# A change to a kernel

A Trainium2 kernel in raw Bass. Each change is traced through the code before it is run; then its result is given, and at the end why.

## The inputs

From the reference program:

~~~python
D_MODEL = 1024
BATCH = 1
SEQ = 128
DEPTH = 2
DEC_BATCH = 1
DEC_SEQ = 512
PAST_LEN = 128
GRID_W = 64
HEAD_DIM = 64
GQA_Q_HEADS = 4
GQA_KV_HEADS = 2
D_GQA_Q = GQA_Q_HEADS * HEAD_DIM
D_GQA_KV = GQA_KV_HEADS * HEAD_DIM
POOL_WINDOWS = (2, 4, 8, 16)
POOL_GROUP_W = 64
D_POOL = POOL_GROUP_W * len(POOL_WINDOWS)
D_CONV = 256
CONV_WIDTH = 31
DIFF_HEADS = 4
D_DIFF = DIFF_HEADS * HEAD_DIM
DIFF_LAMBDA_DIM = HEAD_DIM // 2
D_MIX = D_GQA_Q + D_POOL + D_CONV + D_DIFF
PROJ_SIZES = (D_GQA_Q, D_GQA_KV, D_GQA_KV, D_POOL, 2 * D_CONV, D_DIFF, D_DIFF, D_DIFF)
SPLIT_POINTS = (256, 384, 512, 768, 1280, 1536, 1792)
D_IN_PROJ = 2048
N_EXPERTS = 16
EXPERT_FF = 1024
EC_CAPACITY_FACTOR = 2
N_MOD = 6
Q_BLOCK = 128
ROPE_BASE = 10000.0
EPS = 1e-6
kernel_name = "hybrid_dit_prefix_ctx_step"
F32 = jnp.float32
~~~

The reference program's inputs, by name, type and shape:

~~~text
x_prompt: float32 [1, 128, 1024]
x_sample: float32 [1, 512, 1024]
c: float32 [1, 1024]
cache_gqa_k: float32 [1, 2, 128, 2, 64]
cache_gqa_v: float32 [1, 2, 128, 2, 64]
cache_diff_k: float32 [1, 2, 128, 4, 64]
cache_diff_v: float32 [1, 2, 128, 4, 64]
c_ctx: float32 [1024]
w_mod: float32 [2, 1024, 6144]
b_mod: float32 [2, 6144]
norm1_g: float32 [2, 1024]
w_in: float32 [2, 1024, 2048]
gqa_qn_g: float32 [2, 64]
gqa_kn_g: float32 [2, 64]
pool_w: float32 [2, 4, 64, 64]
pool_scale: float32 [2, 256]
conv_dw_w: float32 [2, 31, 256]
conv_dw_b: float32 [2, 256]
conv_ln_g: float32 [2, 256]
conv_ln_b: float32 [2, 256]
conv_pw_w: float32 [2, 256, 256]
diff_lq1: float32 [2, 32]
diff_lk1: float32 [2, 32]
diff_lq2: float32 [2, 32]
diff_lk2: float32 [2, 32]
diff_subln_g: float32 [2, 64]
w_out: float32 [2, 1024, 1024]
norm2_g: float32 [2, 1024]
router_w: float32 [2, 1024, 16]
exp_w_gate: float32 [2, 16, 1024, 1024]
exp_w_up: float32 [2, 16, 1024, 1024]
exp_w_down: float32 [2, 16, 1024, 1024]
final_g: float32 [1024]
~~~

## The kernel

This version passes the check below. Parts that the changes do not touch are left out, as marked.

~~~python
import concourse.bass as bass
from concourse import mybir
from contextlib import ExitStack
import numpy as np
def backbone_step_kernel(nc, ins, outs):
    F32, U32, BF16 = mybir.dt.float32, mybir.dt.uint32, mybir.dt.bfloat16
    ALU, ACT, AX = mybir.AluOpType, mybir.ActivationFunctionType, mybir.AxisListType
    P = 128
    D = 1024
    LAT, CTX = 512, 128
    TOK = LAT + CTX
    NT = TOK // P
    LT = LAT // P
    KD = D // P
    LAYERS = 2
    EXPERTS = 16
    CAPL, CAPC = 2 * LAT // EXPERTS, 2 * CTX // EXPERTS
    CAP = CAPL + CAPC
    HD = 64
    EPS = 1e-6
    TAPS, PAD = 31, 15
    SEQW = PAD + LAT + PAD + CTX + PAD
    CTX0 = PAD + LAT + PAD
    OUTW = SEQW - 2 * PAD
    ROUNDS = 3 + EXPERTS
    PHASES = 6
    ctx = ExitStack()
    with ctx:
        def sb(name, shape, dt=F32):
            return ctx.enter_context(nc.sbuf_tensor(name, shape, dt))
        def sem(name):
            return ctx.enter_context(nc.semaphore(name))
        ring = sb("ring", [P, 6, 4, D])
        H = sb("H", [P, KD, TOK])
        ident = sb("ident", [P, P])
        mean_w = sb("mean_w", [P, P])
        neghalf = sb("neghalf", [P, 1])
        rope_a = sb("rope_a", [P, LT, 2, HD])
        rope_d = sb("rope_d", [P, LT, 2, HD // 2])
        edge = sb("edge", [P, 2, 2, 8])
# ... lines 41 to 49 stand in the diff
        lamv = sb("lamv", [P, 4, 32])
        lamc = sb("lamc", [P, 2])
        lamw = sb("lamw", [P, 2, 32])
        lams = sb("lams", [P, 8])
# ... lines 54 to 66 stand in the diff
            v = arena[:, at[0]:at[0] + words]
            at[0] += words
            assert at[0] <= ARENA, at[0]
            return v
# ... lines 71 to 73 left out
        stage = carve(2 * 896).rearrange("p (b n) -> p b n", b=2)
        soft = carve(3200)
        Pm = soft[:, 0:1920].rearrange("p (b n) -> p b n", b=3)
# ... lines 77 to 85 stand in the diff
        y = carve(2 * OUTW)
        y3 = y.rearrange("p (i n) -> p i n", i=2)
        wa = carve(SEQW)
        wb = carve(SEQW)
        poolD = carve(2 * OUTW)
        poolD3 = poolD.rearrange("p (i n) -> p i n", i=2)
        sig, tap = wa[:, 0:TOK], wa[:, 0:OUTW]
# ... lines 93 to 99 stand in the diff
        xnb = carve(2 * D).rearrange("p (b n) -> p b n", b=2)
        gated = carve(D)
# ... lines 102 to 120 left out
        PS = ctx.enter_context(nc.psum_tensor("PS", [P, 8, 512], F32))
        flat = PS[:, :, :].rearrange("p b n -> p (b n)")
        def pair(b, n=D):
            return flat[:, b * 512:b * 512 + n]
        x_dram = nc.dram_tensor("x_rows", [TOK, D], F32, kind="Internal").ap()
        xn_dram = nc.dram_tensor("xn_rows", [TOK, D], F32, kind="Internal").ap()
        modg = nc.dram_tensor("mod_gates", [2, 2, D], F32, kind="Internal").ap()
        const_loaded, x_seeded = sem("const_loaded"), sem("x_seeded")
        params_loaded = sem("params_loaded")
        slot_ready = [sem(f"slot_ready{s}") for s in range(6)]
        slot_used = [sem(f"slot_used{s}") for s in range(6)]
        phase_done = sem("phase_done")
        c_turned, silu_c = sem("c_turned"), sem("silu_c")
        tensor_chain = sem("vector_chain")
# ... lines 135 to 141 stand in the diff
        x_loaded = [sem("x_loaded0"), sem("x_loaded1")]
        n_ss, n_rstd, n_xn, n_xT = sem("n_ss"), sem("n_rstd"), sem("n_xn"), sem("n_xT")
# ... lines 144 to 146 left out
        ra_done, rd_done, q_T = sem("ra_done"), sem("rd_done"), sem("q_T")
        f_mm, f_act, f_u = sem("f_mm"), sem("f_act"), sem("f_u")
# ... lines 149 to 157 stand in the diff
        g_loaded = sem("g_loaded")
        xo_loaded = [sem("xo_loaded0"), sem("xo_loaded1")]
# ... lines 160 to 174 left out
        CREDIT = 1
        block = ctx.enter_context(nc.Block())
# ... lines 177 to 198 stand in the diff
                             (rope_a[:, :, :, :], ins["k_rope_a"].rearrange("(t p) a n -> p t a n", p=P)),
                             (rope_d[:, :, :, :], ins["k_rope_d"].rearrange("(t p) a n -> p t a n", p=P)),
# ... lines 201 to 205 left out
                sp.dma_start(dst, src).then_inc(const_loaded, 16)
            def slot_load(l, rnd, s, src):
                sp.wait_ge(slot_used[s], l * ROUNDS + rnd + CREDIT)
                sp.dma_start(ring[:, s, :, :], src.rearrange("(k p) n -> p k n", p=P)).then_inc(slot_ready[s], 16)
# ... lines 210 to 226 left out
        def _(pe):
            mm, tr = nc.tensor.matmul, nc.tensor.transpose
            for s in slot_used:
                pe.sem_inc(s, CREDIT)
# ... lines 231 to 234 left out
            tr(PS[:, 7, 0:16], crow[:, :], ident[0:16, 0:16]).then_inc(c_turned, 1)
            pe.wait_ge(silu_c, 1)
            pe.wait_ge(consts_set, 2)
# ... lines 238 to 269 stand in the diff
                    if uses[0]:
                        pe.wait_ge(b0_evac, 10 * l + uses[0])
# ... lines 272 to 280 left out
                def step_j(l, t):
# ... lines 282 to 287 left out
                    if t == 0:
                        for s in range(4):
                            pe.wait_ge(slot_ready[s], 16 * (l * ROUNDS + 3))
                    for k in range(KD):
                        s, kk = k // 4, k % 4
# ... lines 293 to 310 left out
                def step_f(l, n):
# ... lines 312 to 316 left out
                    s0, c0 = FCHUNK[n]
# ... lines 318 to 333 left out
                for s in range(4):
# ... lines 335 to 351 stand in the diff
                        last = mm(PS[:, b0 + 1, 0:P], lhs, kcT[p0:p0 + kd, cc, :], start=True, stop=True)
# ... lines 353 to 403 stand in the diff
                    mm(PS[:, 2 * i + 1, 0:CTX], pool_w[:, i, :], poolD3[:, i, CTX0 - PAD:OUTW],
                       start=True, stop=True).then_inc(c_mix, 1)
                def channel_mean(b, src, done):
                    for i in range(2):
                        mm(PS[:, b, :], mean_w[:, :], src[:, i, 0:512], start=(i == 0), stop=(i == 1))
# ... lines 409 to 414 stand in the diff
                pe.wait_ge(c_z, 2 * l + 2)
# ... lines 416 to 424 left out
                def project_out(l, t):
                    if t >= 2:
                        pe.wait_ge(o_g, NT * l + t - 1)
                    if t == 0:
                        for s in (4, 5):
                            pe.wait_ge(slot_ready[s], 16 * (l * ROUNDS + 3))
# ... lines 431 to 477 left out
                def expert(l, e, e2, p):
                    done = l * EXPERTS + e
                    rnd = l * ROUNDS + 3 + e
# ... lines 481 to 541 left out
        def _(act):
            do = nc.scalar.activation
            act.sem_inc(e_sil, CREDIT)
# ... lines 545 to 547 left out
            act.dma_start(x_dram[0:LAT, :], ins["x_sample"][0, :, :]).then_inc(x_seeded, 16)
            act.dma_start(x_dram[LAT:TOK, :], ins["x_prompt"][0, :, :]).then_inc(x_seeded, 16)
            act.wait_ge(c_turned, 1)
            do(scT[:, :, :].rearrange("p v j -> p (v j)"), PS[:, 7, 0:16], ACT.Silu).then_inc(silu_c, 1)
            act.wait_ge(x_seeded, 32)
            act.wait_ge(consts_set, 2)
# ... lines 554 to 565 stand in the diff
                    load(lamv[:, i, :], ins[name][bass.ds(l, 1), :].to_broadcast([P, 32]))
                load(lamc[:, :], ins["k_lam"][bass.ds(l, 1), :].to_broadcast([P, 2]))
                load(router[:, :, :], ins["router_w"][l, :, :].rearrange("(k p) e -> p k e", p=P))
                for g in range(4):
                    r0 = HD * (g % 2)
# ... lines 571 to 575 left out
                load(cv[:, P:384], ins["cache_diff_v"][0, l, :, :, :].rearrange("t h d -> t (h d)"))
                act.wait_ge(lam_sums, l + 1)
# ... lines 578 to 587 stand in the diff
                        act.wait_ge(n_xT, NT * l + t - 1)
                    act.dma_start(xt[t % 2], x_dram[t * P:(t + 1) * P, :]).then_inc(x_loaded[t % 2], 16)
                def squares(l, t):
# ... lines 591 to 593 left out
                    do(junk, xt[t % 2], ACT.Square, accum_out=stat[:, t:t + 1]).then_inc(n_ss, 1)
# ... lines 595 to 601 left out
                def step_j(l, t):
# ... lines 603 to 607 left out
                    do(qsq, PS[:, b0, 0:384], ACT.Square).then_inc(p_sq, 1)
# ... lines 609 to 616 left out
                def step_f(l, n):
                    if n in (3, 5):
                        return
                    src = pair(2 + 2 * (n % 3), TOK)
# ... lines 621 to 624 left out
                    else:
                        if n == 4:
                            act.wait_ge(f_u, 2 * l + 1)
                        do(sig, src, ACT.Sigmoid).then_inc(f_act, 1)
# ... lines 629 to 647 left out
                for name, src in (("state_gqa_k", stage[:, 0, 256:384]), ("state_gqa_v", vA[:, LT, :]),
                                  ("state_diff_k", stage[:, 0, 640:896]), ("state_diff_v", vD[:, LT, :])):
                    act.dma_start(outs[name][0, l, :, :, :].rearrange("t h d -> t (h d)"), src)\
# ... lines 651 to 695 stand in the diff
                    do(H[:, chunk, :], src, ACT.Copy, scale=scale).then_inc(done, 1)
                for i in range(2):
                    act.wait_ge(c_mix, 2 * l + i + 1)
                    take_mix(i, pair(2 * i, TOK), 2 + i, c_mixe, scale=pT[:, 16 + i:17 + i])
# ... lines 700 to 705 stand in the diff
                       scale=pT[:, 20 + i:21 + i]).then_inc(c_z, 1)
# ... lines 707 to 710 left out
                for v in range(2):
                    act.dma_start(gb1[:, v, :], modg[v:v + 1, 0, :].to_broadcast([P, D])).then_inc(g_loaded, 16)
                act.dma_start(g2b[0:CAPL, :], modg[0:1, 1, :].to_broadcast([CAPL, D])).then_inc(g_loaded, 16)
                act.dma_start(g2b[CAPL:CAP, :], modg[1:2, 1, :].to_broadcast([CAPC, D])).then_inc(g_loaded, 16)
# ... lines 715 to 720 left out
                for t in range(NT):
# ... lines 722 to 724 left out
                    do(junk2, xo[:, t % 2, :], ACT.Square, accum_out=stat[:, 16 + t:17 + t]).then_inc(o_ss, 1)
# ... lines 726 to 744 left out
                def take_rows(l, n):
                    for part, turned in ((0, e_X0), (1, e_X1)):
                        act.wait_ge(turned, 17 * l + n + 1)
                        for j in range(4):
                            jj = 4 * part + j
                            for v, c0, c1 in ((0, 0, CAPL), (1, CAPL, CAP)):
                                last = do(xeT[:, jj, c0:c1], PS[:, 6 + part, j * CAP + c0:j * CAP + c1],
                                          ACT.Identity, bias=modB[:, 1, v, jj:jj + 1],
                                          scale=modA[:, 1, v, jj:jj + 1])
# ... lines 754 to 783 left out
        def _(dve):
            V = nc.vector
            dve.sem_inc(e_hid, CREDIT)
            dve.sem_inc(e_y, CREDIT)
            chain = [0, 0]
            def link(ins_, bare=False):
                chain[0] += 1
                ins_.then_inc(tensor_chain, 1)
                if bare:
                    wait_apart(dve, tensor_chain, chain[1] + chain[0])
                else:
                    dve.wait_ge(tensor_chain, chain[1] + chain[0])
# ... lines 796 to 798 left out
            def heads(ap, n):
                return ap.rearrange("p (h d) -> p h d", h=n)
            with dve.Fori(0, LAYERS) as l:
                chain[0], chain[1] = 0, l * V_LINKS
                dve.wait_ge(params_loaded, 16 * N_PARAMS * (l + 1))
                link(V.tensor_tensor(lamw[:, :, :], lamv[:, 0:4:2, :], lamv[:, 1:4:2, :], ALU.mult))
                V.tensor_reduce(lams[:, 0:2], lamw[:, :, :], AX.X, ALU.add).then_inc(lam_sums, 1)
                V.tensor_scalar(subg[:, :], head_g[:, 2, :], lamc[:, 1:2], None, ALU.mult)
# ... lines 807 to 826 stand in the diff
                    dve.wait_ge(n_rstd, NT * l + t + 1)
                    V.tensor_scalar(xt[t % 2], xt[t % 2], stat[:, 24 + t:25 + t], None, ALU.mult).then_inc(n_xn, 1)
# ... lines 829 to 836 left out
                def step_j(l, t):
# ... lines 838 to 840 left out
                    V.tensor_reduce(stat[:, 32:38], heads(qsq, 6), AX.X, ALU.add).then_inc(p_ms, 1)
# ... lines 842 to 875 left out
                def step_f(l, n):
# ... lines 877 to 879 left out
                    src = pair(2 + 2 * (n % 3), TOK)
# ... lines 881 to 883 left out
                    V.tensor_tensor(u[:, i, CTX0:CTX0 + CTX], src[:, LAT:TOK], sig[:, LAT:TOK],
                                    ALU.mult).then_inc(f_u, 1)
                normalise(l, 0)
                normalise(l, 1)
                for kind, n in ORDER:
# ... lines 889 to 896 left out
                    elif kind == "f":
# ... lines 898 to 966 stand in the diff
                dve.wait_ge(g_loaded, 64 * (l + 1))
                def residual(l, t):
                    dve.wait_ge(o_mm, NT * l + t + 1)
                    V.tensor_tensor(gated, pair(2 * (t % 2)), gb1[:, 0 if t < LT else 1, :],
                                    ALU.mult).then_inc(o_g, 1)
                    dve.wait_ge(o_g, NT * l + t + 1)
                    dve.wait_ge(xo_loaded[t % 2], 16 * parity_count(l, t))
                    V.tensor_tensor(xo[:, t % 2, :], xo[:, t % 2, :], gated, ALU.add).then_inc(o_x, 1)
                residual(l, 0)
                for t in range(NT):
# ... lines 977 to 980 left out
                    V.tensor_scalar(xnb[:, t % 2, :], xo[:, t % 2, :], stat[:, 24 + t:25 + t], None,
                                    ALU.mult).then_inc(o_xn, 1)
# ... lines 983 to 1020 left out
                def expert(l, e, p):
                    done = l * EXPERTS + e
                    rnd = l * ROUNDS + 3 + e
# ... lines 1024 to 1054 left out
        def _(pool):
            G = nc.gpsimd
            pool.sem_inc(rows_added, CREDIT)
            chain = [0, 0]
            def reach(semaphore, value):
                wait_apart(pool, semaphore, value)
            def link(ins_):
                chain[0] += 1
                ins_.then_inc(pool_chain, 1)
                reach(pool_chain, chain[1] + chain[0])
# ... lines 1065 to 1067 left out
            def rsqrt_mean(out, sums, n, count, done):
                link(G.tensor_scalar(out, sums, 1.0 / count, EPS, ALU.mult, ALU.add))
                G.tensor_tensor(out, out, neghalf[:, :].to_broadcast([P, n]), ALU.pow).then_inc(done, 1)
# ... lines 1071 to 1073 left out
            with pool.Fori(0, LAYERS) as l:
# ... lines 1075 to 1112 left out
                for i in range(2):
# ... lines 1114 to 1126 left out
                    for c0, n in ((0, LAT), (CTX0 - PAD, CTX)):
                        for side in range(2):
                            c = c0 + side * (n - 8)
                            ends = poolD3[:, i, c:c + 8]
# ... lines 1131 to 1150 stand in the diff
                    rsqrt_mean(stat[:, 24 + t:25 + t], stat[:, 16 + t:17 + t], 1, D, o_r)
                finish_phase(l, 5)
# ... lines 1153 to 1158 left out
                def expert(l, e, p):
# ... lines 1160 to 1164 left out
                    pool.indirect_dma_start(x_dram[:, :], bass.IndirectOffsetOnAxis(ap=idxc[0:CAP, p:p + 1], axis=0),
                                            yb[0:CAP, :], None, compute_op=ALU.add).then_inc(e_scat, 16)
# ... lines 1167 to 1171 left out
                finish_phase(l, 6)
            assert chain[0] == G_LINKS, ("G_LINKS", chain[0])
# ... lines 1174 to 1181 stand in the diff
_BANK_USES = [step for step in ORDER if step[0] in "xq"]
XUSE = {n: i for i, (kind, n) in enumerate(_BANK_USES) if kind == "x"}
FCHUNK = ((0, 512), (0, 640), (2, 0), (0, 768), (2, 128), (0, 896))
# ... lines 1185 to 1210 left out
def kernel(**inputs):
# ... lines 1212 to 1214 left out
    arrays, ins, outs = {}, {}, {}
    for name, a in {**inputs, **shape_constants()}.items():
        a = np.ascontiguousarray(a)
        arrays[f"in_{name}"] = a
        ins[name] = nc.dram_tensor(f"in_{name}", a.shape, mybir.dt.from_np(a.dtype), kind="ExternalInput").ap()
    for name, shape in _OUTS.items():
        outs[name] = nc.dram_tensor(f"out_{name}", shape, mybir.dt.float32, kind="ExternalOutput").ap()
# ... lines 1222 to 1224 left out
~~~

## The check

Each version is built for the chip and then run in the instruction-level simulator with its race detector on. The run must end, and the outputs must be finite and agree with the reference within bounds. A version can fail by a data race, a semaphore race, a deadlock, NaN or inf, wrong values, a read of memory that it has not written, or a refusal by the build. The simulator fills memory that was never written with NaN and refuses most reads of bytes that still belong to an earlier tile. The race detector takes semaphore waits and drains, with what follows from them, as order. Queue order serves between TensorE's matmuls and transposes, except in the row-tile case below; on another engine it does not order a compute instruction's write after an earlier compute instruction's read, whatever the distance. It also counts as data races, when nothing orders them, two engines on one PSUM bank and 32-partition quadrant, reads included; two matmuls from different row tiles of one tiling mode into one bank and quadrant; and two Pool instructions in which different Q7 cores both read or both write the same 16 partitions, the cores being counted from each operand's start partition. A wait on an engine's compute instruction covers its earlier compute instructions. Most reads of SBUF or PSUM bytes last written under another tensor's name are refused, padding included.

## Change 1, to the kernel above

~~~diff
--- before.py
+++ after.py
@@ -41,9 +41,8 @@
         invw = sb("invw", [P, 2])
         crow = sb("crow", [16, P])
         scT = sb("scT", [P, 2, KD])
-        prow = sb("prow", [24, P])
-        pT = sb("pT", [P, 24])
-        cwrow = sb("cwrow", [TAPS, 2 * P])
+        pT = sb("pT", [P, 72])
+        mod = sb("mod", [P, 6, KD, 2])
         cwT = sb("cwT", [P, 2, 32])
         head_g = sb("head_g", [P, 3, HD])
         subg = sb("subg", [P, HD])
@@ -54,13 +53,12 @@
         router = sb("router", [P, KD, EXPERTS])
         pool_w = sb("pool_w", [P, 2, P])
         conv_pw = sb("conv_pw", [P, 2, 2 * P])
-        ck = sb("ck", [P, 384])
         cv = sb("cv", [P, 384])
         kcT = sb("kcT", [P, 3, P])
         modA = sb("modA", [P, 2, 2, KD])
         modB = sb("modB", [P, 2, 2, KD])
-        stat = sb("stat", [P, 72])
-        ARENA = 19146
+        stat = sb("stat", [P, 112])
+        ARENA = 18890
         arena = sb("arena", [P, ARENA])
         at = [0]
         def carve(words):
@@ -77,9 +75,11 @@
         PT = soft[:, 1920:3200].rearrange("p (b n) -> p b n", b=2)
         ra1, ra2, rd1, rd2 = soft[:, 0:384], soft[:, 384:768], soft[:, 768:1280], soft[:, 1280:1792]
         qsq = soft[:, 1792:2176]
-        osq = stage[:, 1, 0:256]
+        ck, prow, cwrow = soft[:, 0:384], soft[0:72, 384:384 + P], soft[0:TAPS, 512:768]
+        gate_cols, gate_rows = soft[:, 768:800], soft[0:32, 800:800 + P]
+        o_raw = stage[:, 1, 0:768]
         o_tok = carve(512)
-        o_raw = carve(512)
+        osq = carve(256)
         junk = o_tok.bitcast(BF16)
         poolT = carve(2 * SEQW).rearrange("p (i n) -> p i n", i=2)
         u = carve(2 * SEQW).rearrange("p (i n) -> p i n", i=2)
@@ -93,7 +93,6 @@
         ysq = poolT.rearrange("p i n -> p (i n)")[:, 0:2 * OUTW].rearrange("p (i n) -> p i n", i=2)
         rstd_y = wb[:, 0:OUTW]
         xt = [poolD[:, 0:D], y[:, 0:D]]
-        modrow = arena[0:2, 0:6 * D]
         at[0] = 0
         gb1 = carve(2 * D).rearrange("p (v n) -> p v n", v=2)
         xo = carve(2 * D).rearrange("p (b n) -> p b n", b=2)
@@ -135,7 +134,8 @@
         pool_chain = sem("pool_chain")
         consts_set = sem("consts_set")
         waits_passed = sem("waits_passed")
-        mod_evac, mod_turned = sem("mod_evac"), sem("mod_turned")
+        mod_done, params_turned = sem("mod_done"), sem("params_turned")
+        gates_picked, gates_turned, gates_taken = sem("gates_picked"), sem("gates_turned"), sem("gates_taken")
         kc_turned = sem("kc_turned")
         gates_saved = sem("gates_saved")
         lam_sums, lam_exps = sem("lam_sums"), sem("lam_exps")
@@ -149,9 +149,10 @@
         pads_zero = sem("pads_zero")
         state_saved = sem("state_saved")
         t_scores, t_max, t_exp = sem("t_scores"), sem("t_max"), sem("t_exp")
-        t_comb, t_pT, t_pt, t_pv = sem("t_comb"), sem("t_pT"), sem("t_pt"), sem("t_pv")
-        t_od, t_dss, t_dr, t_otok = sem("t_od"), sem("t_dss"), sem("t_dr"), sem("t_otok")
+        t_pT, t_pt, t_pv, t_taken = sem("t_pT"), sem("t_pt"), sem("t_pv"), sem("t_taken")
+        t_dss, t_dr, t_otok = sem("t_dss"), sem("t_dr"), sem("t_otok")
         t_oT, t_oTe = sem("t_oT"), sem("t_oTe")
+        c_y = sem("c_y")
         c_mix, c_mean, c_yc, c_sq, c_var = sem("c_mix"), sem("c_mean"), sem("c_yc"), sem("c_sq"), sem("c_var")
         c_vs, c_rs, c_yn, c_z, c_pw, c_mixe = (sem("c_vs"), sem("c_rs"), sem("c_yn"), sem("c_z"), sem("c_pw"),
                                                sem("c_mixe"))
@@ -177,22 +178,21 @@
         def wait_apart(eng, semaphore, value):
             eng.wait_ge(semaphore, value)
             eng.sem_inc(waits_passed, 1)
-        N_PARAMS = 27
+        N_PARAMS = 26
         N_CONST = 8
         X_LOADS = (3, 2)
-        MAPS, UNITS = 12, 8
-        STEPS = NT * UNITS
+        MAPS = 12
+        NM = NT * MAPS
+        OUT_AT = 15
+        DVE_TAPS = 16
         def parity_count(l, t):
             return l * X_LOADS[t % 2] + t // 2 + 1
-        def head(uu):
-            t, r = divmod(uu, UNITS)
-            return t, r < 4, r % 4, t * MAPS + (r if r < 4 else 4 + 2 * (r - 4))
-        def maps_of(uu):
-            t, gqa, h, n = head(uu)
-            return [n] if gqa else [n, n + 1]
-        def unit_of(n):
+        def score_map(n):
             t, r = divmod(n, MAPS)
-            return t * UNITS + (r if r < 4 else 4 + (r - 4) // 2)
+            return (t, True, r, 0) if r < 4 else (t, False, (r - 4) // 2, r % 2)
+        def out_slot(n):
+            t, gqa, h, m = score_map(n)
+            return h if gqa else 4 + 4 * m + h
         @block.sync
         def _(sp):
             for dst, src in ((ident[:, :], ins["k_ident"]),
@@ -238,32 +238,27 @@
             with pe.Fori(0, LAYERS) as l:
                 for b in range(6):
                     rnd, m = divmod(b, 3)
-                    if b >= 2:
-                        pe.wait_ge(mod_evac, 6 * l + b - 1)
                     for h in range(2):
                         pe.wait_ge(slot_ready[2 * m + h], 16 * (l * ROUNDS + rnd + 1))
-                        for kk in range(4):
-                            k = 4 * h + kk
-                            for c in range(2):
-                                last = mm(PS[0:2, 2 * (b % 2) + c, :], scT[:, :, k],
-                                          ring[:, 2 * m + h, kk, c * 512:(c + 1) * 512],
-                                          start=(k == 0), stop=(k == KD - 1))
-                        last.then_inc(slot_used[2 * m + h], 1)
-                pe.wait_ge(params_loaded, 16 * N_PARAMS * (l + 1))
-                for i in range(3):
-                    last = tr(PS[:, 7, i * P:(i + 1) * P], ck[:, i * P:(i + 1) * P], ident[:, :])
-                last.then_inc(kc_turned, 1)
-                tr(PS[:, 4, 64:88], prow[:, :], ident[0:24, 0:24])
-                for i in range(2):
-                    tr(PS[:, 4, 96 + 32 * i:96 + 32 * i + TAPS], cwrow[:, i * P:(i + 1) * P],
-                       ident[0:TAPS, 0:TAPS])
-                wait_apart(pe, mod_evac, 6 * l + 6)
-                for bi, b in enumerate((0, 1, 3, 4)):
                     for j in range(KD):
-                        c0 = 2 * (bi * KD + j)
-                        last = tr(PS[:, 4, c0:c0 + 2], modrow[:, b * D + j * P:b * D + (j + 1) * P],
-                                  ident[0:2, 0:2])
-                last.then_inc(mod_turned, 1)
+                        for k in range(KD):
+                            c0 = 2 * (b * KD + j)
+                            last = mm(PS[:, 4, c0:c0 + 2], ring[:, 2 * m + k // 4, k % 4, j * P:(j + 1) * P],
+                                      scT[:, :, k], start=(k == 0), stop=(k == KD - 1))
+                            if j == KD - 1 and k % 4 == 3:
+                                last.then_inc(slot_used[2 * m + k // 4], 1)
+                    if b == 0:
+                        pe.wait_ge(params_loaded, 16 * N_PARAMS * (l + 1))
+                        for i in range(3):
+                            last = tr(PS[:, 7, i * P:(i + 1) * P], ck[:, i * P:(i + 1) * P], ident[:, :])
+                        last.then_inc(kc_turned, 1)
+                        tr(PS[:, 5, 0:72], prow, ident[0:72, 0:72])
+                        for i in range(2):
+                            last = tr(PS[:, 5, 96 + 32 * i:96 + 32 * i + TAPS], cwrow[:, i * P:(i + 1) * P],
+                                      ident[0:TAPS, 0:TAPS])
+                        last.then_inc(params_turned, 1)
+                pe.wait_ge(gates_picked, l + 1)
+                tr(PS[0:32, 6, 0:P], gate_cols, ident[:, :]).then_inc(gates_turned, 1)
                 finish_phase(l, 1)
                 uses = [0]
                 def banks01(l):
@@ -335,17 +330,14 @@
                     pe.nop().then_inc(slot_used[s], 1)
                 finish_phase(l, 2)
                 def scores(l, n):
-                    uu = unit_of(n)
-                    t, gqa, h, n0 = head(uu)
+                    t, gqa, h, m = score_map(n)
                     if n >= 2:
-                        pe.wait_ge(t_exp, NT * MAPS * l + n - 1)
+                        pe.wait_ge(t_exp, NM * l + n - 1)
                     b0 = 2 * (n % 2)
                     if gqa:
-                        p0, kd, qc, kc = HD * (h // 2), HD, h % 2, 2
-                        cc = 0
+                        p0, kd, qc, kc, cc = HD * (h // 2), HD, h % 2, 2, 0
                     else:
-                        p0, kd, qc, kc = HD * (h % 2) + 32 * (n - n0), 32, 3 + h // 2, 5 + h // 2
-                        cc = 1 + h // 2
+                        p0, kd, qc, kc, cc = HD * (h % 2) + 32 * m, 32, 3 + h // 2, 5 + h // 2, 1 + h // 2
                     lhs = qkT[p0:p0 + kd, qc, t * P:(t + 1) * P]
                     if t < LT:
                         mm(PS[:, b0, :], lhs, qkT[p0:p0 + kd, kc, 0:LAT], start=True, stop=True)
@@ -353,51 +345,50 @@
                     else:
                         last = mm(PS[:, b0, 0:P], lhs, qkT[p0:p0 + kd, kc, LAT:TOK], start=True, stop=True)
                     last.then_inc(t_scores, 1)
-                def turn_probs(l, uu):
-                    t, gqa, h, n0 = head(uu)
-                    n = maps_of(uu)[-1]
-                    if gqa:
-                        pe.wait_ge(t_exp, NT * MAPS * l + n + 1)
-                    else:
-                        pe.wait_ge(t_comb, 4 * NT * l + 4 * t + h + 1)
-                    if uu >= 1:
-                        pe.wait_ge(t_pt, STEPS * l + uu)
+                def turn_probs(l, n):
+                    t = n // MAPS
+                    pe.wait_ge(t_exp, NM * l + n + 1)
+                    if n >= 1:
+                        pe.wait_ge(t_pt, NM * l + n)
+                    if n > OUT_AT:
+                        pe.wait_ge(t_oTe, NT * l + (n - OUT_AT - 1) // MAPS + 1)
                     for c in range(LT + 1 if t < LT else 1):
                         last = tr(PS[:, 4 + c // 4, (c % 4) * P:(c % 4 + 1) * P],
                                   Pm[:, n % 3, c * P:(c + 1) * P], ident[:, :])
                     last.then_inc(t_pT, 1)
-                def values(l, uu):
-                    t, gqa, h, n0 = head(uu)
-                    if uu % UNITS == 0 and t >= 2:
-                        pe.wait_ge(t_oTe, NT * l + t - 1)
-                    pe.wait_ge(t_pt, STEPS * l + uu + 1)
-                    n = LT + 1 if t < LT else 1
-                    o0 = h * HD if gqa else 256 + h * HD
-                    for c in range(n):
-                        kt = c if t < LT else LT
+                def values(l, n):
+                    t, gqa, h, m = score_map(n)
+                    if n % MAPS == 0 and t >= 1:
+                        pe.wait_ge(t_taken, NT * l + t)
+                    pe.wait_ge(t_pt, NM * l + n + 1)
+                    chunks = LT + 1 if t < LT else 1
+                    o0 = HD * out_slot(n)
+                    for c in range(chunks):
                         if c == LT:
                             v = cv[:, HD * (h // 2):HD * (h // 2 + 1)] if gqa else cv[:, P + HD * h:P + HD * (h + 1)]
                         else:
+                            kt = c if t < LT else LT
                             v = vA[:, kt, HD * (h // 2):HD * (h // 2 + 1)] if gqa else vD[:, kt, HD * h:HD * (h + 1)]
-                        last = mm(PS[:, 6 + t % 2, o0:o0 + HD], PT[:, uu % 2, c * P:(c + 1) * P], v,
-                                  start=(c == 0), stop=(c == n - 1))
+                        last = mm(PS[:, 6 + o0 // 512, o0 % 512:o0 % 512 + HD], PT[:, n % 2, c * P:(c + 1) * P], v,
+                                  start=(c == 0), stop=(c == chunks - 1))
                     last.then_inc(t_pv, 1)
-                def turn_out(l, t):
+                def turn_out(l, t, n):
                     pe.wait_ge(t_otok, NT * l + t + 1)
+                    pe.wait_ge(t_pt, NM * l + min(n + 1, NM))
                     for c in range(4):
-                        last = tr(PS[:, 6 + t % 2, c * P:(c + 1) * P], o_tok[:, c * P:(c + 1) * P], ident[:, :])
+                        last = tr(PS[:, 4, c * P:(c + 1) * P], o_tok[:, c * P:(c + 1) * P], ident[:, :])
                     last.then_inc(t_oT, 1)
                 scores(l, 0)
-                for uu in range(STEPS + 3):
-                    if uu + 1 < STEPS:
-                        for n in maps_of(uu + 1):
-                            scores(l, n)
-                    if uu < STEPS:
-                        turn_probs(l, uu)
-                    if 1 <= uu <= STEPS:
-                        values(l, uu - 1)
-                    if uu >= UNITS + 2 and (uu - 2) % UNITS == 0:
-                        turn_out(l, (uu - 2) // UNITS - 1)
+                scores(l, 1)
+                for n in range(NM + 4):
+                    if n + 2 < NM:
+                        scores(l, n + 2)
+                    if n < NM:
+                        turn_probs(l, n)
+                    if 1 <= n <= NM:
+                        values(l, n - 1)
+                    if n >= OUT_AT and (n - OUT_AT) % MAPS == 0:
+                        turn_out(l, (n - OUT_AT) // MAPS, n)
                 finish_phase(l, 3)
                 for i in range(2):
                     mm(PS[:, 2 * i, :], pool_w[:, i, :], poolD3[:, i, 0:LAT], start=True, stop=True)
@@ -409,6 +400,7 @@
                         last = mm(PS[:, b + 1, 0:OUTW - 512], mean_w[:, :], src[:, i, 512:OUTW],
                                   start=(i == 0), stop=(i == 1))
                     last.then_inc(done, 1)
+                pe.wait_ge(c_y, l + 1)
                 channel_mean(4, y3, c_mean)
                 pe.wait_ge(c_sq, 2 * l + 2)
                 channel_mean(6, ysq, c_var)
@@ -554,12 +546,11 @@
             with act.Fori(0, LAYERS) as l:
                 def load(dst, src):
                     act.dma_start(dst, src).then_inc(params_loaded, 16)
-                for v in range(2):
-                    load(modrow[v:v + 1, :], ins["b_mod"][bass.ds(l, 1), :])
+                load(prow[24:72, :], ins["b_mod"][l, :].rearrange("(j p) -> j p", p=P))
                 for r0, name, n in ((0, "norm1_g", 8), (8, "norm2_g", 8), (16, "pool_scale", 2),
                                     (18, "conv_dw_b", 2), (20, "conv_ln_g", 2), (22, "conv_ln_b", 2)):
                     load(prow[r0:r0 + n, :], ins[name][l, :].rearrange("(j p) -> j p", p=P))
-                load(cwrow[:, :], ins["conv_dw_w"][l, :, :])
+                load(cwrow, ins["conv_dw_w"][l, :, :])
                 for i, name in enumerate(("gqa_qn_g", "gqa_kn_g", "diff_subln_g")):
                     load(head_g[:, i, :], ins[name][bass.ds(l, 1), :].to_broadcast([P, HD]))
                 for i, name in enumerate(("diff_lq1", "diff_lk1", "diff_lq2", "diff_lk2")):
@@ -578,10 +569,11 @@
                 do(lams[:, 2:4], lams[:, 0:2], ACT.Exp).then_inc(lam_exps, 1)
                 act.wait_ge(kc_turned, l + 1)
                 do(kcT[:, :, :].rearrange("p i n -> p (i n)"), PS[:, 7, 0:384], ACT.Copy)
-                act.wait_ge(mod_evac, 6 * l + 6)
-                for i, b in enumerate((2, 5)):
-                    act.dma_start(modg[:, i, :], modrow[:, b * D:(b + 1) * D]).then_inc(gates_saved, 16)
-                wait_apart(act, gates_saved, 32 * (l + 1))
+                act.wait_ge(gates_turned, l + 1)
+                do(gate_rows, PS[0:32, 6, 0:P], ACT.Copy).then_inc(gates_taken, 1)
+                act.wait_ge(gates_taken, l + 1)
+                act.dma_start(modg.rearrange("v i (j p) -> (v i j) p", p=P), gate_rows).then_inc(gates_saved, 16)
+                wait_apart(act, gates_saved, 16 * (l + 1))
                 finish_phase(l, 1)
                 def load_x(l, t):
                     if t >= 2:
@@ -651,45 +643,33 @@
                        .then_inc(state_saved, 16)
                 finish_phase(l, 2)
                 def exponentials(l, n):
-                    uu = unit_of(n)
-                    t, gqa, h, n0 = head(uu)
-                    act.wait_ge(t_max, NT * MAPS * l + n + 1)
+                    t, gqa, h, m = score_map(n)
+                    act.wait_ge(t_max, NM * l + n + 1)
                     if n >= 3:
-                        act.wait_ge(t_pT, STEPS * l + unit_of(n - 3) + 1)
+                        act.wait_ge(t_pT, NM * l + n - 2)
                     w = TOK if t < LT else P
+                    r = 64 + 12 * (t % 2) + out_slot(n)
                     do(Pm[:, n % 3, 0:w], pair(2 * (n % 2), w), ACT.Exp, bias=stat[:, 8 + n % 4:9 + n % 4],
-                       scale=(HD ** -0.5 if gqa else 32 ** -0.5),
-                       accum_out=stat[:, 12 + n % 4:13 + n % 4]).then_inc(t_exp, 1)
-                def take_probs(l, uu):
-                    t, gqa, h, n0 = head(uu)
-                    act.wait_ge(t_pT, STEPS * l + uu + 1)
-                    if uu >= 2:
-                        act.wait_ge(t_pv, STEPS * l + uu - 1)
-                    w = TOK if t < LT else P
-                    do(PT[:, uu % 2, 0:w], pair(4, w), ACT.Copy).then_inc(t_pt, 1)
-                def take_heads(l, t):
-                    act.wait_ge(t_pv, STEPS * l + UNITS * (t + 1))
-                    if t >= 1:
-                        act.wait_ge(t_otok, NT * l + t)
-                    do(o_raw, PS[:, 6 + t % 2, :], ACT.Copy).then_inc(t_od, 1)
+                       scale=(HD ** -0.5 if gqa else 32 ** -0.5), accum_out=stat[:, r:r + 1]).then_inc(t_exp, 1)
+                def take_probs(l, n):
+                    act.wait_ge(t_pT, NM * l + n + 1)
+                    if n >= 2:
+                        act.wait_ge(t_pv, NM * l + n - 1)
+                    w = TOK if n // MAPS < LT else P
+                    do(PT[:, n % 2, 0:w], pair(4, w), ACT.Copy).then_inc(t_pt, 1)
                 def take_out(l, t):
                     act.wait_ge(t_oT, NT * l + t + 1)
-                    src = PS[:, 6 + t % 2, :].rearrange("p (c n) -> p c n", c=4)
+                    src = PS[:, 4, :].rearrange("p (c n) -> p c n", c=4)
                     do(H[:, 0:2, t * P:(t + 1) * P], src[:, 0:2, :], ACT.Copy)
                     do(H[:, 6:8, t * P:(t + 1) * P], src[:, 2:4, :], ACT.Copy).then_inc(t_oTe, 1)
                 exponentials(l, 0)
-                for uu in range(STEPS + 3):
-                    if uu < STEPS and len(maps_of(uu)) == 1:
-                        take_probs(l, uu)
-                    if uu + 1 < STEPS:
-                        for n in maps_of(uu + 1):
-                            exponentials(l, n)
-                    if uu < STEPS and len(maps_of(uu)) == 2:
-                        take_probs(l, uu)
-                    if uu >= UNITS and uu % UNITS == 0:
-                        take_heads(l, uu // UNITS - 1)
-                    if uu >= UNITS + 2 and (uu - 2) % UNITS == 0:
-                        take_out(l, (uu - 2) // UNITS - 1)
+                for n in range(NM + 4):
+                    if n + 1 < NM:
+                        exponentials(l, n + 1)
+                    if n < NM:
+                        take_probs(l, n)
+                    if n >= OUT_AT and (n - OUT_AT) % MAPS == 0:
+                        take_out(l, (n - OUT_AT) // MAPS)
                 wait_apart(act, state_saved, 64 * (l + 1))
                 finish_phase(l, 3)
                 def take_mix(i, src, chunk, done, scale=1.0):
@@ -700,6 +680,8 @@
                 for i in range(2):
                     act.wait_ge(c_yc, 2 * l + i + 1)
                     do(ysq[:, i, :], y3[:, i, :], ACT.Square).then_inc(c_sq, 1)
+                act.wait_ge(c_vs, l + 1)
+                do(rstd_y, rstd_y, ACT.Sqrt).then_inc(c_rs, 1)
                 for i in range(2):
                     act.wait_ge(c_yn, 2 * l + i + 1)
                     do(y3[:, i, :], y3[:, i, :], ACT.Silu, bias=pT[:, 22 + i:23 + i],
@@ -807,20 +789,22 @@
                 dve.wait_ge(lam_exps, l + 1)
                 link(V.tensor_tensor(lams[:, 4:5], lams[:, 3:4], lams[:, 2:3], ALU.subtract))
                 V.tensor_scalar(lams[:, 5:6], lams[:, 4:5], lamc[:, 0:1], None, ALU.subtract)
-                for b in range(6):
-                    rnd, m = divmod(b, 3)
-                    dve.wait_ge(slot_used[2 * m + 1], l * ROUNDS + rnd + 1 + CREDIT)
-                    V.tensor_tensor(modrow[:, b * D:(b + 1) * D], pair(2 * (b % 2))[0:2, :],
-                                    modrow[:, b * D:(b + 1) * D], ALU.add).then_inc(mod_evac, 1)
-                dve.wait_ge(mod_turned, l + 1)
+                dve.wait_ge(params_turned, l + 1)
                 V.tensor_copy(cwT[:, :, 0:TAPS],
-                              PS[:, 4, 96:160].rearrange("p (i n) -> p i n", i=2)[:, :, 0:TAPS])
-                link(V.tensor_copy(pT[:, :], PS[:, 4, 64:88]))
-                modT = PS[:, 4, 0:64].rearrange("p (b j v) -> p b v j", b=4, j=KD)
+                              PS[:, 5, 96:160].rearrange("p (i n) -> p i n", i=2)[:, :, 0:TAPS])
+                link(V.tensor_copy(pT[:, :], PS[:, 5, 0:72]))
+                dve.wait_ge(slot_used[5], l * ROUNDS + 2 + CREDIT)
+                link(V.tensor_tensor(mod[:, :, :, :].rearrange("p b j v -> p (b j) v"),
+                                     PS[:, 4, 0:96].rearrange("p (c v) -> p c v", v=2),
+                                     pT[:, 24:72].unsqueeze(2).to_broadcast([P, 48, 2]), ALU.add))
+                for i, b in enumerate((2, 5)):
+                    last = V.tensor_copy(gate_cols.rearrange("p (v i j) -> p v i j", v=2, i=2)[:, :, i, :],
+                                         mod[:, b, :, :].rearrange("p j v -> p v j"))
+                last.then_inc(gates_picked, 1)
                 for n in range(2):
-                    V.tensor_copy(modB[:, n, :, :], modT[:, 2 * n, :, :])
+                    V.tensor_copy(modB[:, n, :, :], mod[:, 3 * n, :, :].rearrange("p j v -> p v j"))
                     for v in range(2):
-                        V.scalar_tensor_tensor(modA[:, n, v, :], modT[:, 2 * n + 1, v, :], 1.0,
+                        V.scalar_tensor_tensor(modA[:, n, v, :], mod[:, 3 * n + 1, :, v], 1.0,
                                                pT[:, KD * n:KD * (n + 1)], ALU.add, ALU.mult)
                 finish_phase(l, 1)
                 def normalise(l, t):
@@ -898,69 +882,65 @@
                         step_f(l, n)
                 finish_phase(l, 2)
                 def maximum(l, n):
-                    uu = unit_of(n)
-                    t, gqa, h, n0 = head(uu)
+                    t, gqa, h, m = score_map(n)
                     w = TOK if t < LT else P
-                    dve.wait_ge(t_scores, NT * MAPS * l + n + 1)
+                    dve.wait_ge(t_scores, NM * l + n + 1)
                     link(V.reduce_max(stat[:, 44 + n % 2:45 + n % 2], pair(2 * (n % 2), w), AX.X))
                     if n >= 4:
-                        dve.wait_ge(t_exp, NT * MAPS * l + n - 3)
+                        dve.wait_ge(t_exp, NM * l + n - 3)
                     V.tensor_scalar(stat[:, 8 + n % 4:9 + n % 4], stat[:, 44 + n % 2:45 + n % 2],
                                     -(HD ** -0.5) if gqa else -(32 ** -0.5), None, ALU.mult).then_inc(t_max, 1)
-                def combine(l, uu):
-                    t, gqa, h, n0 = head(uu)
-                    w = TOK if t < LT else P
-                    n = maps_of(uu)[-1]
-                    dve.wait_ge(t_exp, NT * MAPS * l + n + 1)
-                    if gqa:
-                        r0 = 64 + 4 * (t % 2) + h
-                        V.reciprocal(stat[:, r0:r0 + 1], stat[:, 12 + n % 4:13 + n % 4])
-                        return
-                    link(V.reciprocal(stat[:, 48:50], stat[:, 12 + n0 % 4:14 + n0 % 4]))
-                    V.tensor_scalar(stat[:, 50:51], stat[:, 49:50], lams[:, 5:6], None, ALU.mult)
-                    link(V.tensor_scalar(Pm[:, n0 % 3, 0:w], Pm[:, n0 % 3, 0:w], stat[:, 48:49], None, ALU.mult))
-                    V.scalar_tensor_tensor(Pm[:, n % 3, 0:w], Pm[:, n % 3, 0:w], stat[:, 50:51],
-                                           Pm[:, n0 % 3, 0:w], ALU.mult, ALU.add).then_inc(t_comb, 1)
+                def take_heads(l, t):
+                    sums = stat[:, 64 + 12 * (t % 2):76 + 12 * (t % 2)]
+                    over = stat[:, 88:100]
+                    dve.wait_ge(t_exp, NM * l + MAPS * (t + 1))
+                    link(V.reciprocal(over, sums))
+                    link(V.tensor_scalar(over[:, 8:12], over[:, 8:12], lams[:, 5:6], None, ALU.mult))
+                    dve.wait_ge(t_pv, NM * l + MAPS * (t + 1))
+                    V.tensor_tensor(heads(o_raw, 12), heads(pair(6, 768), 12),
+                                    over.unsqueeze(2).to_broadcast([P, 12, HD]), ALU.mult).then_inc(t_taken, 1)
+                    dve.wait_ge(t_taken, NT * l + t + 1)
+                    link(V.tensor_tensor(o_raw[:, 256:512], o_raw[:, 256:512], o_raw[:, 512:768], ALU.add))
+                    link(V.tensor_tensor(osq, o_raw[:, 256:512], o_raw[:, 256:512], ALU.mult))
+                    V.tensor_reduce(stat[:, 52:56], heads(osq, 4), AX.X, ALU.add).then_inc(t_dss, 1)
                 def sub_norm(l, t):
-                    dve.wait_ge(t_od, NT * l + t + 1)
-                    diff = o_raw[:, 256:512]
                     if t >= 1:
                         dve.wait_ge(t_oT, NT * l + t)
-                    link(V.tensor_tensor(osq, diff, diff, ALU.mult))
-                    V.tensor_reduce(stat[:, 52:56], heads(osq, 4), AX.X, ALU.add).then_inc(t_dss, 1)
-                    V.tensor_tensor(heads(o_tok[:, 0:256], 4), heads(o_raw[:, 0:256], 4),
-                                    stat[:, 64 + 4 * (t % 2):68 + 4 * (t % 2)].unsqueeze(2)
-                                    .to_broadcast([P, 4, HD]), ALU.mult)
+                    V.tensor_copy(o_tok[:, 0:256], o_raw[:, 0:256])
                     dve.wait_ge(t_dr, NT * l + t + 1)
-                    link(V.tensor_tensor(heads(osq, 4), heads(diff, 4),
+                    link(V.tensor_tensor(heads(osq, 4), heads(o_raw[:, 256:512], 4),
                                          stat[:, 56:60].unsqueeze(2).to_broadcast([P, 4, HD]), ALU.mult))
                     V.tensor_tensor(heads(o_tok[:, 256:512], 4), heads(osq, 4),
                                     subg[:, :].unsqueeze(1).to_broadcast([P, 4, HD]), ALU.mult).then_inc(t_otok, 1)
-                def conv_tap(k):
+                def conv_tap(i, k):
                     if k == 0:
-                        link(V.tensor_scalar(y3[:, 0, :], u[:, 0, 0:OUTW], cwT[:, 0, 0:1], pT[:, 18:19],
+                        link(V.tensor_scalar(y3[:, i, :], u[:, i, 0:OUTW], cwT[:, i, 0:1], pT[:, 18 + i:19 + i],
                                              ALU.mult, ALU.add))
                     else:
-                        link(V.scalar_tensor_tensor(y3[:, 0, :], u[:, 0, k:k + OUTW], cwT[:, 0, k:k + 1],
-                                                    y3[:, 0, :], ALU.mult, ALU.add))
+                        link(V.scalar_tensor_tensor(y3[:, i, :], u[:, i, k:k + OUTW], cwT[:, i, k:k + 1],
+                                                    y3[:, i, :], ALU.mult, ALU.add))
+                taps = [(0, k) for k in range(TAPS)] + [(1, k) for k in range(DVE_TAPS)]
                 maximum(l, 0)
-                for uu in range(STEPS + 3):
-                    if uu < STEPS:
-                        combine(l, uu)
-                    if uu + 1 < STEPS:
-                        for n in maps_of(uu + 1):
-                            maximum(l, n)
-                    if uu < TAPS:
-                        conv_tap(uu)
-                    if uu >= UNITS + 1 and (uu - 1) % UNITS == 0:
-                        sub_norm(l, (uu - 1) // UNITS - 1)
+                maximum(l, 1)
+                for n in range(NM + 4):
+                    if n + 2 < NM:
+                        maximum(l, n + 2)
+                    if n >= MAPS and n % MAPS == 0:
+                        take_heads(l, n // MAPS - 1)
+                    elif n >= MAPS and n % MAPS == 1:
+                        sub_norm(l, n // MAPS - 1)
+                    elif taps:
+                        conv_tap(*taps.pop(0))
+                assert not taps
                 finish_phase(l, 3)
+                V.tensor_tensor(y3[:, 1, :], y3[:, 1, :], wb[:, 0:OUTW], ALU.add).then_inc(c_y, 1)
                 dve.wait_ge(c_mean, l + 1)
                 for i in range(2):
                     V.tensor_tensor(y3[:, i, :], y3[:, i, :], pair(4, OUTW), ALU.subtract).then_inc(c_yc, 1)
                 dve.wait_ge(c_var, l + 1)
                 V.tensor_scalar(rstd_y, pair(6, OUTW), EPS, None, ALU.add).then_inc(c_vs, 1)
                 dve.wait_ge(c_rs, l + 1)
+                link(V.reciprocal(rstd_y, rstd_y))
                 for i in range(2):
                     V.tensor_tensor(y3[:, i, :], y3[:, i, :], rstd_y, ALU.mult).then_inc(c_yn, 1)
                 finish_phase(l, 4)
@@ -1131,20 +1111,18 @@
                             last = G.tensor_tensor(ends, ends, edge[:, i, side, :], ALU.mult)
                     link(last)
                     link(G.tensor_tensor(poolD3[:, i, :], poolD3[:, i, :], x[:, PAD:PAD + OUTW], ALU.subtract))
-                per_tile = TAPS // NT
-                for k in range(TAPS):
-                    if k == 0:
-                        link(G.tensor_scalar(y3[:, 1, :], u[:, 1, 0:OUTW], cwT[:, 1, 0:1], pT[:, 19:20],
-                                             ALU.mult, ALU.add))
-                    else:
-                        link(G.tensor_scalar(tap, u[:, 1, k:k + OUTW], cwT[:, 1, k:k + 1], None, ALU.mult))
-                        link(G.tensor_tensor(y3[:, 1, :], y3[:, 1, :], tap, ALU.add))
-                    if k % per_tile == per_tile - 1 and k // per_tile < NT:
-                        reach(t_dss, NT * l + k // per_tile + 1)
-                        rsqrt_mean(stat[:, 56:60], stat[:, 52:56], 4, HD, t_dr)
+                own = list(range(DVE_TAPS, TAPS))
+                for t in range(NT):
+                    reach(t_dss, NT * l + t + 1)
+                    rsqrt_mean(stat[:, 56:60], stat[:, 52:56], 4, HD, t_dr)
+                    for k in own[4 * t:4 * t + 4]:
+                        if k == DVE_TAPS:
+                            link(G.tensor_scalar(wb[:, 0:OUTW], u[:, 1, k:k + OUTW], cwT[:, 1, k:k + 1], None,
+                                                 ALU.mult))
+                        else:
+                            link(G.tensor_scalar(tap, u[:, 1, k:k + OUTW], cwT[:, 1, k:k + 1], None, ALU.mult))
+                            link(G.tensor_tensor(wb[:, 0:OUTW], wb[:, 0:OUTW], tap, ALU.add))
                 finish_phase(l, 3)
-                reach(c_vs, l + 1)
-                G.tensor_tensor(rstd_y, rstd_y, neghalf[:, :].to_broadcast([P, OUTW]), ALU.pow).then_inc(c_rs, 1)
                 finish_phase(l, 4)
                 for t in range(NT):
                     reach(o_ss, NT * l + t + 1)
@@ -1174,8 +1152,8 @@
             for t in range(NT):
                 reach(fin_ss, t + 1)
                 last = rsqrt_mean(stat[:, 24 + t:25 + t], stat[:, 16 + t:17 + t], 1, D, fin_r)
-V_LINKS = 176
-G_LINKS = 97
+V_LINKS = 169
+G_LINKS = 65
 ORDER = (("x", 0), ("s", 2), ("x", 1), ("j", 0), ("s", 3), ("x", 2), ("j", 1), ("q", 0), ("s", 4), ("x", 3), ("j", 2),
          ("q", 1), ("x", 4), ("j", 3), ("q", 2), ("j", 4), ("q", 3), ("f", 0), ("q", 4), ("f", 1), ("f", 2),
          ("f", 3), ("f", 4), ("f", 5))
~~~

### Trace

1. Hunks in order.
 - Tensors: `prow`, `cwrow`, `ck` move into `soft`; `pT` grows to 72, `mod` is new, `stat` is 112 wide, ARENA 18890.
 - Carving: `o_raw` = `stage[:, 1, 0:768]`, `osq` carved (256); `modrow` is gone.
 - Semaphores: `mod_done`, `params_turned`, `gates_*`, `t_taken`, `c_y`. N_PARAMS 26.
 - PE: modulation is now weights-stationary into bank 4; transposes go to banks 5, 6, 7.
 - Attention: one step per map (NM = 60), outputs in banks 6 and 7, `turn_out` in bank 4.
 - ACT: loads, gate path, `exponentials`, `take_probs`, `take_out`, a Sqrt.
 - DVE: parameters, `take_heads`, `sub_norm`, taps, `c_y`, reciprocal.
 - Pool: 15 taps into `wb`; pow on `rstd_y` removed. V_LINKS 169, G_LINKS 65.

2. Space. `o_raw` carve falls by 512 and `osq` adds 256, so the arena falls 256 words: 19146 − 256 = 18890, matching. Standalone tensors lose prow 128, pT 24, cwrow 256, ck 384, stat 72 = 864 words and gain 72 + 96 + 112 = 280. The total shrinks.

3. Parameter loads. Two `modrow` loads become one, so 27 becomes 26. `prow[24:72]` takes b_mod as 48 rows of 128, chunk b*8+j; rows 0..23 come from six loads (8+8+2+2+2+2). All 72 rows are written. `ck` is `soft[:, 0:384]`, prow 384:512, cwrow 512:768, gate_cols 768:800, gate_rows 800:928: disjoint. In layer 1, do these loads overwrite live `soft`? Phase 3 use (Pm, PT) precedes phases 4 to 6, each closed by `finish_phase`; the later arena aliases restart at `at[0] = 0`, as `modrow` did, and end with `finish_phase(l, 6)`. Closed by those barriers.

4. Modulation. `mm(PS[:, 4, c0:c0+2], ring[..., j*128..], scT[:, :, k])` gives out[m, v] = sum over K of W[K, j*128+m]·c. For b=0, j=0: c0=0; b=5, j=7: c0=94. One group is open at a time, k inner 0..7; `start` clears the bank's bits but leaves data, per the Trainium skill's PSUM page, and finished groups are not added to again. Correct. At j=7, k=3 increments slot 2m, k=7 slot 2m+1: two increments per slot over b, as before. The wait on slot_ready[2m+1] stands before the loops. Slot h=0's release comes at j=7, k=3, after which only half 1 is read. Good.

5. DVE read of bank 4: `dve.wait_ge(slot_used[5], l * ROUNDS + 2 + CREDIT)`. Slot 5 = m=2, h=1; its second increment is b=5, j=7, k=7, the last matmul. Values before it in layer l: CREDIT + l*ROUNDS + 1. So it waits for all of bank 4. DVE reads bank 5 while PE writes bank 4: different banks. Bank 5 reads follow `params_turned`, which is incremented on the last cwrow transpose, and PE queue order covers the prow one. `mod_done` is unused; harmless.

6. Bank 5 transposes: tr of prow [72,128] gives [128,72] at columns 0:72, cwrow at 96:127 and 128:159. The identity is 72x72. Transposes into one bank set no conflicting accumulation. `cwT` copy reads 160-96=64 as (2,32)[..31]. `ident` is loaded in constants; PE's wait for it stands in the left-out opening.

7. `mod` add: shape [P,48,2] from PSUM one input, broadcast pT in SBUF: legal, and linked after the pT copy. Gate columns: view v,i,j with v=2,i=2,j=8, writes from `mod[:, b]` as v,j. `gates_picked` is on the second copy; an engine's wait covers earlier ones. The transpose gives row v*16+i*8+j, matching `modg.rearrange("v i (j p) -> (v i j) p")`, mergeable since v, i, j have nested strides 2048, 1024, 128. `modB`, `modA` read `mod` after link. b indices: 0,1 and 3,4: 3n and 3n+1, matching the old (0,1,3,4) order.

8. Gate rows: ACT copies PS[0:32, 6], waits on its own `gates_taken`, issues the DMA, waits 16(l+1). One DMA gives 16 per layer. Readers of modB before `finish_phase(l, 1)`? None printed.
 kcT: bank 7 read by ACT after kc_turned; PE then writes 5, 4, 6. Different banks. The kcT copy with act.wait kc_turned precedes; no cycle: ACT waits on lam_sums from DVE before that, and DVE then waits lam_exps, params_turned. For `kc_turned` and `params_turned`, PE needs in this phase only slots and params; before the gate transpose it also waits `gates_picked` from DVE. No loop.

9. Attention, PE. Scores n in bank pair 2*(n%2): banks 0-1 or 2-3. n≥2 waits t_exp n-1, i.e. map n-2 done; the exp of n-2 follows its max. turn_probs n: t_exp n+1, t_pt n (PT copy of n-1 done reading banks 4-5). values n-1 waits t_pt n, writes banks 6/7. Slots: out_slot gqa 0..3, diff m=0 4..7, m=1 8..11; slots 0-7 bank 6, 8-11 bank 7. Since `start` clears only bits, finished heads remain.

10. Could the issue order deadlock? Step n=0: PE scores 2 waits t_exp ≥ 1; ACT exponentials(0) needs t_max 1; DVE maximum 0, 1. ACT: exponentials(1), take_probs(0); PE: scores 2, turn 0. DVE step 0 maximum(2) waits t_scores 3. Middle n=12: DVE maximum(14), then take_heads(0): t_exp 12, t_pv 12. t_pv 12 = values(11), issued by PE at step 12 after scores(14) and turn_probs(12). scores(14) needs t_exp 13, i.e. exp(12), whose max was done at DVE step 10. exp(12) (ACT step 11) needs t_pT 10. turn_probs(12) needs exp(12), t_pt 12: take_probs(11), which needs t_pv 10. All available. values(12) at PE step 13 waits t_taken 1. That take_heads has no wait on Pool. PE step 13 first runs scores(15), needing t_exp 14: exp(13), max(13) done at DVE step 11. Fine.

11. DVE step 13: maximum(15) waits scores(15); sub_norm(0) waits t_dr from Pool, which waits t_dss. Pool has t_dss 1, then taps. For tile 0, no taps come earlier. For t=1, Pool's four taps precede `reach(t_dss)`; no cross dependency. PE turn_out(0) at n=15: t_otok 1, t_pt min(16) = take_probs(15), reachable at ACT step 15 after turn_probs(15); ACT's take_out(0) at 15 comes after take_probs(15). turn_probs(16): `n > OUT_AT` waits t_oTe (16-16)//12+1 = 1. At n=28, (12)//12+1=2, t=1's turn_out at 27. Good. Last t=4: n=63 = NM+3, in range(64). t_pt min(64,60)=60.
 ACT step 15's exponentials(16) needs t_pT 14 and t_max 17; DVE maximum(16) at step 14. Good.

12. Hazards on `stat` sums: r = 64+12*(t%2)+slot, up to 87; `over` 88:100. exp of tile 2 rewrites tile 0's sums at n=24; is the reciprocal for tile 0 ordered before? ACT exp(24) waits t_max 25, from DVE at step 22, after take_heads(0) at step 12. DVE's reciprocal was linked. Tile t=1 take_heads at step 24 reads 76..87. Fine. Bias slots 8+n%4: max n waits t_exp n-3, exp(n-4). stat[44+n%2] reuse is DVE against DVE: maximum(n+1) writes the other slot; maximum(n+2)'s reduce follows a link in maximum(n+1) that covers the earlier read.

13. `o_raw` on `stage[:, 1, 0:768]`: stage's row 1, 0:768 was read in phase 2; state outputs read `stage[:, 0, ...]` only. The state DMAs in flight read row 0, not row 1. `o_raw` rewrite at take_heads(1): sub_norm(0)'s readers are DVE; the TT writing o_raw in take_heads(1) follows two links. The `osq` write in take_heads(1) after sub_norm(0)'s read: linked, too. stat[52:56] rewritten by DVE after Pool's read: sub_norm waited t_dr, covering it. stat[56:60] rewritten by Pool after t_dss t+1, whose DVE instruction follows the earlier reads. o_tok: sub_norm waits t_oT. In sub_norm the V.tensor_copy reads o_raw[:, 0:256], written before t_taken wait. The reduction reads osq after link; sub_norm's osq write vs that reduction read: t_dr follows t_dss. Closed.

14. `junk = o_tok.bitcast(BF16)`: o_tok is 512 words, unchanged. `gb1`, `xo` alias area restart at 0, behind phase barriers.

15. Taps on Pool and `wb`: does `tap = wa[:, 0:OUTW]` and `wb` collide with the pooling scratch? Pool's pooling precedes on Pool, ending with `link`. DVE's y3[:, 1] vs Pool's `wb`: separate. `xt` aliases poolD and y, phase 2 only. Link counts: old Pool taps 1+60... 30*2+1=61, new 1+14*2=29: fall 32; 97−32=65. rsqrt links are 5 both ways; the pow was unlinked.

16. DVE V_LINKS: old: maximum 60; combine gqa 0, diff 2*20=40; sub_norm 2*5=10; taps 31; total 141. New: maximum 60; take_heads 4 links per tile: reciprocal, scalar, add, square = 20; sub_norm 1 each = 5; taps 47: 132. Difference −9. Prologue, in the changed lines: old 1 (pT), new 2: +1. Tail: +1 reciprocal. 176−9+1+1=169. Matches.
 Taps popped: n from 0 to 63; taken by heads at n=12,24,36,48,60 and norms 13,25,37,49,61: 10 slots, leaving 54 ≥ 47. `assert not taps` holds; last sub_norm at 61.

17. Is link enough for `take_heads`' `over[:, 8:12]` scale? Slots 8..11 are m=1, times lams[5] = (exp2−exp1)−const, i.e. minus lambda, as before. `lams[:, 5:6]` in the prologue is followed by links.

18. Tail. `c_y`: add after finish_phase(l,3), so Pool's wb is ordered if that barrier is. c_y then PE channel_mean reads y3; the DVE subtract then waits c_mean. rstd_y = wb[:, 0:OUTW]: DVE writes it after reading wb in the c_y add, with c_var between, which follows PE's c_y wait. Var: scalar adds EPS, ACT waits c_vs, Sqrt in place, c_rs, DVE reciprocal linked, multiply. rstd = 1/sqrt, correct. The Pool pow is gone, so c_vs/c_rs counts remain one per layer.

19. PSUM handover into phase 4: c_mean in banks 4-5, after take_out's bank 4 reads and the phase barrier. ACT `take_mix` of banks 0-3 continues. Bank 6 at gates vs phase 2 is barrier-closed. During attention, ACT reads banks 4-5 while PE writes: turn_probs waits t_pt, turn_out likewise. DVE take_heads reads banks 6-7 in one [P,768] access; PE values(12) waits t_taken. DVE's max and ACT's exp on the same banks: t_max orders exp, and scores(n+2) waits exp, before maximum(n+2).

20. PT reuse: take_probs(n) waits t_pv n-1, values(n-2). Pm: exp n waits t_pT n-2, turn_probs(n-3). Row tiles of scores: different heads use p0 of 0, 64, 32, 96. One map's matmuls go into its own banks, and successive maps in the same pair are gated by t_exp. Neighbouring maps use different banks. Closed. A subtle row-tile point: K=72 and K=31 transposes go into bank 5 back to back. `prow` with K=72 uses a full-height tile; `cwrow` with K=31 starts at partition 0 with a 32-row tile. The removed code had the same pair, at K=24 and K=31, both 32-row tiles in bank 4. Now the pair spans two tile heights. The check names different row tiles of one tiling mode; 128-row and 32-row belong to different modes, and both include row group 0, so the array shares rows. Left in doubt but small.

21. Weighing: counts, waits and aliases agree. The riskiest new access is the DVE read of banks 6-7 in `take_heads`, closed by `dve.wait_ge(t_pv, NM * l + MAPS * (t + 1))` and PE's `t_taken` wait. A residual doubt is whether the omitted phase barrier and scratch aliases carry what they seem to. The forecast is a pass.

Verdict before the run: it passes the check (chance of passing: 73 in 100).

### Result

The version passed the check.

## Why change 1 passed

A near version was refused by the build:

~~~text
AssertionError: ran out of SBUF while allocating tensor arena (dt.float32[128, 19146]); need 76584B, have 75328B (base=154016, top=229344)
  line 1204, in kernel: backbone_step_kernel(nc, ins, outs)
  line 67, in backbone_step_kernel: arena = sb("arena", [P, ARENA])
  line 30, in sb: return ctx.enter_context(nc.sbuf_tensor(name, shape, dt))
~~~

From that version to this one (the hunks that bear on the fault; 6 others are left out):

~~~diff
--- before.py
+++ after.py
@@ -42,10 +42,6 @@
         crow = sb("crow", [16, P])
         scT = sb("scT", [P, 2, KD])
-        prow = sb("prow", [72, P])
         pT = sb("pT", [P, 72])
         mod = sb("mod", [P, 6, KD, 2])
-        gate_cols = sb("gate_cols", [P, 32])
-        gate_rows = sb("gate_rows", [32, P])
-        cwrow = sb("cwrow", [TAPS, 2 * P])
         cwT = sb("cwT", [P, 2, 32])
         head_g = sb("head_g", [P, 3, HD])
@@ -58,5 +54,4 @@
         pool_w = sb("pool_w", [P, 2, P])
         conv_pw = sb("conv_pw", [P, 2, 2 * P])
-        ck = sb("ck", [P, 384])
         cv = sb("cv", [P, 384])
         kcT = sb("kcT", [P, 3, P])
@@ -64,5 +59,5 @@
         modB = sb("modB", [P, 2, 2, KD])
         stat = sb("stat", [P, 112])
-        ARENA = 19146
+        ARENA = 18890
         arena = sb("arena", [P, ARENA])
         at = [0]
@@ -81,8 +76,9 @@
         ra1, ra2, rd1, rd2 = soft[:, 0:384], soft[:, 384:768], soft[:, 768:1280], soft[:, 1280:1792]
         qsq = soft[:, 1792:2176]
+        ck, prow, cwrow = soft[:, 0:384], soft[0:72, 384:384 + P], soft[0:TAPS, 512:768]
+        gate_cols, gate_rows = soft[:, 768:800], soft[0:32, 800:800 + P]
         o_raw = stage[:, 1, 0:768]
         o_tok = carve(512)
         osq = carve(256)
-        carve(256)
         junk = o_tok.bitcast(BF16)
         poolT = carve(2 * SEQW).rearrange("p (i n) -> p i n", i=2)
~~~

The place that could most easily have broken is SBUF space, since `mod`, a wider `pT` and a wider `stat` are added. The rule comes from the build's message: the arena must fit between base 154016 and top 229344, which is 75328 B. The near version's `ARENA = 19146` needs 76584 B, so it is 1256 B short.

Cutting the arena to 18890 words saves only 1024 B, which is not enough alone. The lines `ck, prow, cwrow = soft[:, 0:384], ...` and `gate_cols, gate_rows = soft[:, 768:800], ...` also remove five separate tensors: 384 + 128 + 256 + 32 + 128 = 928 words, or 3712 B. The arena then needs 75560 B of about 79040 B.

Sharing `soft` is sound because the slices are disjoint within words 0 to 928. The gate DMA is also finished before `soft` is reused, by `wait_apart(act, gates_saved, 16 * (l + 1))` ahead of `finish_phase(l, 1)`. The body of `finish_phase` is not printed.

The near version's link counts are not printed. In this version, recounting the change from the old 176 and 97 gives the 169 and 65 that the code sets; the printed assert checks `G_LINKS`.

On a chip. No chip run of this version is shown, and a pass in the simulator leaves that open.

The trace in hindsight. Step 2 decided the space: 864 words of separate tensors go, 280 come, and the arena loses 256, a net fall of 840 words or 3360 B. Step 3 showed the `soft` slices disjoint. Steps 15 and 16 recount to 65 and 169.

Steps 3, 14, 18 and 19 rested on `finish_phase`, whose body is left out. Step 13 rested on left-out phase 2 reads of `stage`.

The pass settles, for the checker, step 20's doubt over the K=72 and K=31 transposes into one bank, and step 21's over the barriers and aliases.

To carry over. When a change adds SBUF tensors to a kernel whose arena nearly fills the partition, total the separate tensors and the arena in bytes. For buffers moved into shared scratch, check that slices are disjoint and that every read, DMA included, ends before reuse.
